# A change to a kernel

A Trainium2 kernel in raw Bass. Each change is traced through the code before it is run; then its result is given, and at the end why.

## The inputs

From the reference program:

~~~python
D_MODEL = 1024
BATCH = 1
SEQ = 4096
DEPTH = 1
D_MIX = D_MODEL
D_POOL = D_MIX // 2
D_MLSTM = D_MIX - D_POOL
POOL_WINDOWS = (2, 4, 8, 16)
N_POOL_GROUPS = len(POOL_WINDOWS)
POOL_GROUP_DIM = D_POOL // N_POOL_GROUPS
N_HEADS = 4
HEAD_DIM = D_MLSTM // N_HEADS
CONV_WIDTH = 4
CHUNK = 128
EPS = 1e-6
OFF_U = 0
OFF_ZP = OFF_U + D_POOL
OFF_Q = OFF_ZP + D_POOL
OFF_K = OFF_Q + D_MLSTM
OFF_V = OFF_K + D_MLSTM
OFF_O = OFF_V + D_MLSTM
OFF_ZM = OFF_O + D_MLSTM
OFF_G = OFF_ZM + D_MLSTM
D_IN_PROJ = OFF_G + 2 * N_HEADS
kernel_name = "hymba_pool_mlstm_adaln_block"
_drawn_inputs = setup_inputs
def setup_inputs(seed: int = 0) -> dict:
    key = jax.random.key(seed)
    ks = jax.random.split(key, 16)
    nrm = jax.random.normal
    f32 = jnp.float32
    x = nrm(ks[0], (BATCH, SEQ, D_MODEL), f32)
    c = nrm(ks[1], (BATCH, D_MODEL), f32)
    norm_g = 1.0 + 0.02 * nrm(ks[2], (DEPTH, D_MODEL), f32)
    w_ada = 0.5 * D_MODEL ** -0.5 * nrm(ks[3], (DEPTH, D_MODEL, 3 * D_MODEL), f32)
    b_ada = 0.01 * nrm(ks[4], (DEPTH, 3 * D_MODEL), f32)
    w_in = D_MODEL ** -0.5 * nrm(ks[5], (DEPTH, D_MODEL, D_IN_PROJ), f32)
    b_igate = 0.1 * nrm(ks[6], (DEPTH, N_HEADS), f32)
    b_fgate = jnp.linspace(3.0, 6.0, N_HEADS, dtype=f32)[None, :] + 0.1 * nrm(ks[7], (DEPTH, N_HEADS), f32)
    b_gates = jnp.concatenate([b_igate, b_fgate], axis=-1)
    conv_w = 0.5 * nrm(ks[8], (DEPTH, CONV_WIDTH, 2 * D_MLSTM), f32)
    conv_b = 0.02 * nrm(ks[9], (DEPTH, 2 * D_MLSTM), f32)
    w_pool = POOL_GROUP_DIM ** -0.5 * nrm(ks[10], (DEPTH, N_POOL_GROUPS, POOL_GROUP_DIM, POOL_GROUP_DIM), f32)
    ls_pool = 1.0 + 0.1 * nrm(ks[11], (DEPTH, D_POOL), f32)
    mh_norm_g = 1.0 + 0.02 * nrm(ks[12], (DEPTH, D_MLSTM), f32)
    w_out = D_MIX ** -0.5 * nrm(ks[13], (DEPTH, D_MIX, D_MODEL), f32)
    final_g = 1.0 + 0.02 * nrm(ks[14], (D_MODEL,), f32)
    return {"x": x, "c": c, "norm_g": norm_g, "w_ada": w_ada, "b_ada": b_ada,
            "w_in": w_in, "b_gates": b_gates, "conv_w": conv_w, "conv_b": conv_b,
            "w_pool": w_pool, "ls_pool": ls_pool, "mh_norm_g": mh_norm_g,
            "w_out": w_out, "final_g": final_g}
def setup_inputs(seed=0):
    import zlib
    import numpy as np
    out = dict(_drawn_inputs(seed))
    spreads = {}
    factors = {'norm_g': 8.0,
     'b_ada': 8.0,
     'conv_b': 64.0,
     'ls_pool': 3.945,
     'mh_norm_g': 64.0,
     'final_g': 8.827,
     'conv_w': 3.968}
    for name, (base, spread) in spreads.items():
        noise = np.random.default_rng([zlib.crc32(name.encode()), seed]).standard_normal(out[name].shape)
        drawn = base * np.exp(spread * noise) if base else spread * noise
        out[name] = __import__('jax').numpy.asarray(drawn.astype(out[name].dtype))
    for name, factor in factors.items():
        out[name] = (out[name] * factor).astype(out[name].dtype)
    return out
~~~

## The kernel

This version passes the check below. Parts that the changes do not touch are left out, as marked.

~~~python
from contextlib import ExitStack
import numpy as np
import concourse.bass as bass
from concourse import mybir
F32 = mybir.dt.float32
F32R = mybir.dt.float32r
BF16 = mybir.dt.bfloat16
ALU = mybir.AluOpType
ACT = mybir.ActivationFunctionType
AX = mybir.AxisListType
P = 128
D = 1024
KT = D // P
SEQ = 4096
BLK = 512
NB = SEQ // BLK
NC = BLK // P
NH = 4
# ... lines 19 to 21 left out
OFF_U, OFF_ZP, OFF_Q, OFF_K, OFF_V, OFF_O, OFF_ZM, OFF_G = (512 * i for i in range(8))
# ... lines 23 to 26 left out
V_UNITS = KT
V_HELD = 4
UNITS = V_UNITS + 2 * 24
# ... lines 30 to 35 left out
SLOT = 1152
# ... lines 37 to 55 left out
OFFSET = {"q": OFF_Q, "k": OFF_K, "z": OFF_ZM, "o": OFF_O, "u": OFF_U, "zp": OFF_ZP}
def unit0(name, i):
    return V_UNITS + 2 * TILES.index((name, i))
U_UNITS = [unit0("u", g) + half for g in range(4) for half in range(2)]
RAW_UNITS = [m for m in range(UNITS) if m not in U_UNITS]
RAW_NO = {m: n for n, m in enumerate(RAW_UNITS)}
# ... lines 62 to 64 left out
FOLD_TILE = 7
def build(nc, x, c, norm_g, w_ada, b_ada, w_in, b_gates, conv_w, conv_b, w_pool, ls_pool, mh_norm_g,
          w_out, final_g, consts, out):
    ring_at, _ = nc.bump_sbuf(RING * SLOT * 4)
    wo_at, _ = nc.bump_sbuf(KT * D * 4)
    with ExitStack() as ctx:
        def sb(name, shape, dt=F32):
            return ctx.enter_context(nc.sbuf_tensor("sb_" + name, shape, dt))
        def bank(name):
            return ctx.enter_context(nc.psum_tensor("ps_" + name, [P, 512], F32))
        def sem(name):
            return ctx.enter_context(nc.semaphore(name))
        hT_hi, hT_lo = sb("hT_hi", [P, KT, BLK], F32R), sb("hT_lo", [P, KT, BLK], F32R)
        wo_hi = sb("wo_hi", [P, KT, D], F32R)
        wo_raw = nc.alloc_sbuf_tensor_at("sb_wo_raw", [P, KT, D], F32, offset=wo_at)
        wo_lo = nc.alloc_sbuf_tensor_at("sb_wo_lo", [P, KT, D], F32R, offset=wo_at)
        w_raw = nc.alloc_sbuf_tensor_at("sb_w_raw", [P, RING, SLOT], F32, offset=ring_at)
        w_split = nc.alloc_sbuf_tensor_at("sb_w_split", [P, RING, SLOT], F32R, offset=ring_at)
        w_hi, w_lo = w_split[:, :, 0:512], w_split[:, :, 512:1024]
        wv_hi, wv_lo = w_split[:, :, 0:WV], w_split[:, :, V_LO:V_LO + WV]
        w_kept = nc.dram_tensor("w_kept", [UNITS, P, SLOT], F32, kind="Internal").ap()
        mixp_hi, mixp_lo = sb("mixp_hi", [P, NH, BLK], F32R), sb("mixp_lo", [P, NH, BLK], F32R)
        mixm_hi, mixm_lo = sb("mixm_hi", [P, 2, NH, P], F32R), sb("mixm_lo", [P, 2, NH, P], F32R)
        qT, kT, oz = sb("qT", [P, NH, BLK]), sb("kT", [P, NH, BLK]), sb("oz", [P, NH, BLK])
        v = sb("v", [P, NC, NH, P + 1])
        shifted = sb("shifted", [P, 2, HALO + BLK])
        acc_cv = sb("acc_cv", [P, HALO + BLK])
        tanh = sb("tanh", [P, BLK])
        halo_qk, halo_u = sb("halo_qk", [P, 8, CW - 1]), sb("halo_u", [P, NH, HALO])
        silu_zp = sb("silu_zp", [P, BLK])
        dmat = sb("dmat", [P, NH, P])
        q_in = sb("q_in", [P, NH, P])
        k_w = sb("k_w", [P, NH, P])
        hm = sb("hm", [P, NH, P])
        cmem = sb("cmem", [P, NH, P + 1])
# ... lines 100 to 105 stand in the diff
        cst = sb("cst", [P, K_END])
        warm = sb("warm", [P, NH, 15])
        par = sb("par", [P, C_END])
        gain, shift = sb("gain", [P, KT]), sb("shift", [P, KT])
        silu_c = sb("silu_c", [P, KT])
        mg4, ls2 = sb("mg4", [P, NH]), sb("ls2", [P, NH])
        bg = sb("bg", [P, 8])
        ones = sb("ones", [P, 1])
        g_pre = sb("g_pre", [P, NC, 8])
        g_abs, g_e, lf = sb("g_abs", [P, 16]), sb("g_e", [P, 16]), sb("lf", [P, 16])
        b_cum = sb("b_cum", [P, 32])
        a_pad = sb("a_pad", [P, P])
        inter_row = silu_zp[0:16, 0:P]
        aT, cmax, mp_diag = silu_zp[0:16, 0:P], silu_zp[0:16, P:2 * P], silu_zp[0:16, 2 * P:2 * P + 16]
        diag = sb("diag", [P, 16])
        m_prev, m_last = sb("m_prev", [P, 20]), sb("m_last", [P, 16])
        mp_col = sb("mp_col", [16, 1])
        m_row = sb("m_row", [P, P])
        m_wide, inter_wide = sb("m_wide", [P, NH, P], F32R), sb("inter_wide", [P, NH, P], F32R)
        chunk_sel = sb("chunk_sel", [P, NC], F32R)
        head_mask = sb("head_mask", [16, NH])
        expo = sb("expo", [P, 3, 16])
        row_sel = expo[:, 0, :]
        den, rden = sb("den", [P, NH]), sb("rden", [P, NH])
        h_sq, h_var, h_rs = sb("h_sq", [P, NH]), sb("h_var", [P, NH]), sb("h_rs", [P, NH])
        x_sq, x_var, x_rs = sb("x_sq", [P, 2]), sb("x_var", [P, 2]), sb("x_rs", [P, 2])
        o_sq, o_var, o_rs = sb("o_sq", [P, 2]), sb("o_var", [P, 2]), sb("o_rs", [P, 2])
# ... lines 133 to 140 left out
        fold_raw = [dmat[:, :, :].rearrange("p h t -> p (h t)"), x_in[:, 0, 0:512]]
# ... lines 142 to 149 left out
        wout_loaded = [sem(f"wout_loaded{k}") for k in range(KT)]
# ... lines 151 to 166 left out
        fold_loaded = [sem("fold_loaded0"), sem("fold_loaded1")]
        fold_T, fold_T_copied, fold_mm = sem("fold_T"), sem("fold_T_copied"), sem("fold_mm")
        fold_hi, fold_lo = sem("fold_hi"), sem("fold_lo")
        fold_kept = [sem("fold_kept0"), sem("fold_kept1")]
        y_ready = sem("y_ready")
        bro_full, bro_free = sem("bro_full"), sem("bro_free")
        sco_full, sco_free = sem("sco_full"), sem("sco_free")
# ... lines 174 to 181 left out
        y_hi, y_lo, m_hi, m_lo = sem("y_hi"), sem("y_lo"), sem("m_hi"), sem("m_lo")
        res_loaded = [sem("res_loaded0"), sem("res_loaded1")]
        stored = [sem("stored0"), sem("stored1")]
        o_sq_done, o_var_done, o_rs_done, o_ready = (
            sem("o_sq_done"), sem("o_var_done"), sem("o_rs_done"), sem("o_ready"))
# ... lines 187 to 189 left out
        w_in_v = w_in[0].rearrange("(k p) n -> p k n", p=P)
        w_ada_v = w_ada[0].rearrange("(k p) n -> p k n", p=P)
        ada_buf = [t[:, :, :].rearrange("p h (a n) -> p (h a) n", n=256) for t in (qT, kT, oz)]
        def reach(eng, sem, value):
            if not (isinstance(value, int) and value <= 0):
                eng.wait_ge(sem, value)
        def unit_used(eng, b, m):
            if m < V_UNITS - 1:
                eng.wait_ge(w_used, b * 31 + (m + 1))
            elif m == V_UNITS - 1:
                eng.wait_ge(v_done, b + 1)
            else:
                t, half = divmod(m - V_UNITS, 2)
                if half == 0:
# ... lines 204 to 220 left out
        def _(sp):
            def slot_free(b, m):
                before = range(UNITS) if m >= UNITS else range(m)
                same = [n for n in before if n % RING == m % UNITS % RING]
                if same:
                    unit_used(sp, b, same[-1])
            def kept_wait(m):
                sp.wait_ge(w_kept_done[m % RING], 16 * ([n for n in KEEP_ORDER if n % RING == m % RING].index(m) + 1))
            def load_raw(m, b=0):
                slot_free(b, m)
                if m - RING in (KEEP_FIRST if b == 0 else KEEP_SECOND):
                    kept_wait(m - RING)
                if m < V_UNITS:
                    src, dst = w_in_v[:, m, OFF_V:OFF_V + 512], w_raw[:, m % RING, V_LO:V_LO + 512]
                    sp.dma_start(w_raw[:, m % RING, V_LO + 512:V_LO + WV],
                                 w_in_v[:, m, OFF_G:OFF_G + 8]).then_inc(wg_loaded[m % RING], 16)
                else:
                    name, i = TILES[(m - V_UNITS) // 2]
                    half = (m - V_UNITS) % 2
                    off = OFFSET[name] + P * i
                    src = w_in_v[:, 4 * half:4 * half + 4, off:off + P]
                    dst = w_raw[:, m % RING, 512:1024].rearrange("p (k n) -> p k n", n=P)
                sp.dma_start(dst, src).then_inc(w_loaded[m % RING], 16)
            def keep_w(m, b=0):
                sp.wait_ge(w_lo_done, split_no(b, m) + 1)
                sp.dma_start(both(w_kept[m], m), both(w_split[:, m % RING, :], m).bitcast(F32)).then_inc(w_kept_done[m % RING], 16)
            def load_w(b, m):
                slot_free(b, m)
# ... lines 249 to 265 stand in the diff
                    sp.wait_ge(x_T, nb * PREPS + (2 * c - 2))
                elif c >= 2:
                    sp.wait_ge(par_ready, 1)
                    sp.wait_ge(x_sq_done, c - 1)
# ... lines 270 to 280 stand in the diff
            sp.wait_ge(rows_zeroed, 1)
            for at, src in ((C_NG, norm_g[0].rearrange("(t p) -> t p", p=P)), (C_C, c[0].rearrange("(t p) -> t p", p=P)),
                            (C_BA, b_ada[0].rearrange("(t p) -> t p", p=P)),
                            (C_CW, conv_w[0].rearrange("j (t p) -> (j t) p", p=P)),
                            (C_CB, conv_b[0].rearrange("(t p) -> t p", p=P)),
                            (C_LS, ls_pool[0].rearrange("(t p) -> t p", p=P)),
                            (C_MG, mh_norm_g[0].rearrange("(t p) -> t p", p=P))):
                sp.dma_start(rows[at:at + src.shape[0], :], src).then_inc(par_loaded, 16)
            def load_ada(g):
                if g == 11:
                    sp.wait_ge(gate_summed, 1)
                elif g >= 3:
                    sp.wait_ge(ada_used, g - 2)
                sp.dma_start(ada_buf[g % 3], w_ada_v[:, :, 256 * g:256 * g + 256]).then_inc(ada_loaded[g % 3], 16)
            def load_wout(k):
                sp.dma_start(wo_raw[:, k, :], w_out[0, P * k:P * k + P, :]).then_inc(wout_loaded[k], 16)
            for g in range(3):
                load_ada(g)
            load_x(0, 0, True)
            load_x(0, 1, True)
            for g in range(3, 8):
                load_ada(g)
                if g == 5:
                    load_x(0, 2, True)
                    load_x(0, 3, True)
            sp.dma_start(bg[:, :], b_gates[0].partition_broadcast(P)).then_inc(misc_loaded, 16)
            for m in range(4):
                load_raw(m)
            sp.dma_start(wpool[:, :, :], w_pool[0].rearrange("g c d -> c g d")).then_inc(misc_loaded, 16)
            for g in range(8, 11):
                load_ada(g)
            for m in range(4, RING):
                load_raw(m)
            load_ada(11)
            sp.dma_start(fg[:, :], final_g.partition_broadcast(P)).then_inc(fg_loaded, 16)
            def one_block(b, last, first=False, second=False):
                wout_units = {V_UNITS + 2 * k + 4: k for k in range(KT)} if first else {}
                if first:
                    keep_w(0)
                for m in range(RING, UNITS):
                    if first:
                        if m - RING + 1 in KEEP_FIRST:
                            keep_w(m - RING + 1)
                        if m in RAW_NO:
                            load_raw(m)
                        else:
                            f = U_UNITS.index(m)
                            if m - RING in KEEP_FIRST:
# ... lines 329 to 338 stand in the diff
                        if m in KEEP_SECOND:
                            load_raw(m, 1)
                        else:
                            if m - RING in KEEP_SECOND:
                                kept_wait(m - RING)
                            load_w(b, m)
                    else:
                        load_w(b, m)
                    if m in wout_units:
                        load_wout(wout_units[m])
                    if m == 46 and first:
                        sp.wait_ge(gate_bc, 1)
                        sp.wait_ge(fold_T, 2 * NH)
                    if m == (46 if first else 42) and not last:
                        load_x(b + 1, 0)
                        load_x(b + 1, 1)
                    if m == 50:
                        load_res(b, 0)
                        load_res(b, 1)
                if first:
                    for m in range(UNITS - RING + 1, UNITS):
                        if m in RAW_NO:
                            keep_w(m)
                    for m in range(UNITS - RING, UNITS):
                        if m in RAW_NO:
                            kept_wait(m)
                if not last:
# ... lines 366 to 381 left out
            for i in range(2):
                sp.wait_ge(stored[i], 16 * 2 * NB)
        @block.tensor
        def _(pe):
# ... lines 386 to 389 left out
            def prep(nb, p, src=x_in):
                c, half = p // 2, p % 2
                if half == 0:
# ... lines 393 to 395 left out
                for i in range(4):
                    k = 4 * half + i
# ... lines 398 to 401 left out
            pe.transpose(kv[0][:, 0:P], x_res[:, 0, 0:P], ident).then_inc(par_T, 1)
# ... lines 403 to 410 left out
            def gate_broadcast():
                pe.wait_ge(gate_summed, 4)
                pe.wait_ge(v_copied_act, 1)
                for n in range(KT):
                    dst = kv[n // 4][:, chunk(n % 4)]
                    pe.matmul(dst, col(par, C_BA + 2 * KT + n), ident, start=True, stop=False)
# ... lines 417 to 423 left out
            for p in range(2, PREPS):
                prep(0, p, x_in if p < 4 else x_res)
            pe.wait_ge(setup_done, 1)
            def one_block(b, last_block, first=False, second=False):
                def acc_wait(name, i):
                    t = TASK[name, i]
                    reach(pe, acc_free[t % 2], b * (TASKS // 2) + t // 2)
                    return acc[t % 2]
                def w_wait(m):
                    if (first and m in RAW_NO) or (second and m in KEEP_SECOND):
# ... lines 434 to 436 left out
                def tile(name, i):
                    dst = acc_wait(name, i)
                    for half in range(2):
                        m = unit0(name, i) + half
                        w_wait(m)
                        for k in range(4):
                            kk = 4 * half + k
                            last = split3(dst[:, :], w_hi[:, m % RING, chunk(k)], w_lo[:, m % RING, chunk(k)],
                                          hT_hi[:, kk, :], hT_lo[:, kk, :], kk == 0, kk == KT - 1)
                        if half == 0:
# ... lines 447 to 449 left out
                def bro_wait(u):
                    reach(pe, bro_free, b * B_USES + u)
                def v_part(k, chunks):
                    w_wait(k)
                    left, right = slice(0, 256), slice(256, WV)
                    for j in chunks:
                        st_hi, st_lo = hT_hi[:, k, chunk(j)], hT_lo[:, k, chunk(j)]
                        split3(v_left[j], st_hi, st_lo, wv_hi[:, k % RING, left], wv_lo[:, k % RING, left],
                               k == 0 and j % 2 == 0, k == KT - 1 and j % 2 == 1)
                        last = split3(v_right[j][:, 0:WV - 256], st_hi, st_lo, wv_hi[:, k % RING, right],
                                      wv_lo[:, k % RING, right], k == 0, k == KT - 1)
                    return last
                pe.wait_ge(h_lo, b * PREPS + PREPS // 2)
                reach(pe, c_done, b * NC)
                reach(pe, sco_free, b * S_USES)
# ... lines 465 to 468 left out
                for k in range(V_UNITS):
                    last = v_part(k, (2, 3) if k < V_HELD else range(NC))
                    last.then_inc(w_used if k < KT - 1 else v_done, 1)
                def fold_transposed(f):
# ... lines 473 to 476 left out
                    pe.wait_ge(fold_loaded[f % 2], 16 * (f // 2 + 1))
                    for i in range(4):
                        last = pe.transpose(num[0][:, chunk(i)], fold_raw[f % 2][:, chunk(i)], ident)
                    last.then_inc(fold_T, 1)
                def fold_product(f):
                    pe.wait_ge(fold_T_copied, f + 1)
                    if f:
                        pe.wait_ge(fold_lo, f)
# ... lines 485 to 487 left out
                for t, (name, i) in enumerate(TILES[:16]):
                    tile(name, i)
                    if t == 1 and first:
# ... lines 491 to 508 left out
                    if first and 0 <= t - FOLD_TILE - 1 < 2 * NH:
                        fold_product(t - FOLD_TILE - 1)
                    if first and 0 <= t - FOLD_TILE < 2 * NH:
                        fold_transposed(t - FOLD_TILE)
                def heads_to_scores(j):
# ... lines 514 to 518 left out
                    reach(pe, sco_free, b * S_USES + SCO["qk", j])
                    for h in range(NH):
                        last = pe.matmul(sco[:, chunk(h)], kT[:, h, chunk(j)], qT[:, h, chunk(j)], start=True, stop=True)
# ... lines 522 to 525 left out
                def keys_transposed(j):
                    if first and j == 0:
                        pe.wait_ge(wout_scaled, KT)
                    reach(pe, c_done, b * NC + j)
# ... lines 530 to 536 left out
                def numerator_and_update(j):
                    if first and j == 0:
                        pe.wait_ge(fold_lo, 2 * NH)
                    pe.wait_ge(sco_free, b * S_USES + (SCO["qk", j] + 1))
                    pe.wait_ge(bro_free, b * B_USES + (7 + 2 * j))
                    reach(pe, h_ready, b * NC + j)
# ... lines 543 to 562 left out
                    inter_rows(j)
                    tile("zp", j)
                    if j > 0:
                        hm_transposed(j - 1)
                    numerator_and_update(j)
                def out_m(i):
                    j, cols = i // 2, slice(512 * (i % 2), 512 * (i % 2) + 512)
                    dst = acc_wait("out", i)
                    if first and i == 0:
                        pe.wait_ge(wout_lo_done, KT)
                    if i % 2 == 0:
                        pe.wait_ge(m_lo, b * NC + (j + 1))
                    for h in range(NH):
                        split3(dst[:, :], mixm_hi[:, j % 2, h, :], mixm_lo[:, j % 2, h, :],
                               wo_hi[:, NH + h, cols], wo_lo[:, NH + h, cols], h == 0, False)
                def out_p(i):
                    j, cols = i // 2, slice(512 * (i % 2), 512 * (i % 2) + 512)
                    dst = acc[TASK["out", i] % 2]
                    if i == 0:
                        pe.wait_ge(y_lo, b * NH + NH)
                    for g in range(NH):
                        last = split3(dst[:, :], mixp_hi[:, g, chunk(j)], mixp_lo[:, g, chunk(j)],
                                      wo_hi[:, g, cols], wo_lo[:, g, cols], False, g == NH - 1)
                    last.then_inc(acc_full, 1)
                def prep_next(p):
                    if not last_block:
                        if p == 0:
# ... lines 590 to 598 stand in the diff
                    out_p(i)
                    if i == 1:
                        hm_transposed(3)
                    if i in (2, 4, 6):
                        prep_next(i)
                        prep_next(i + 1)
            one_block(0, False, True)
            for b in range(1, NB - 1):
                one_block(b, False, second=b == 1)
            one_block(NB - 1, True)
        @block.scalar
        def _(act):
            def split_w(m, b=0):
                if m not in (RAW_NO if b == 0 else KEEP_SECOND):
                    return
                act.wait_ge(w_loaded[m % RING], 16 * (b * SLOT_LOADS[m % RING] + m // RING + 1))
                if m < V_UNITS:
                    act.wait_ge(wg_loaded[m % RING], 16 * (m // RING + 1))
                hi, lo = halves(m)
                act.activation(w_split[:, m % RING, hi], w_raw[:, m % RING, lo], ACT.Copy).then_inc(w_hi_done, 1)
            def prep_sq(nb, c, src=x_in):
                act.wait_ge(x_loaded[c % 2], 16 * (nb * 2 + (c // 2 + 1)))
                act.activation(junk, src[:, c % 2, :], ACT.Square,
                               accum_out=x_sq[:, c % 2:c % 2 + 1]).then_inc(x_sq_done, 1)
            def prep_hi(nb, p):
                act.wait_ge(h_full, nb * PREPS + (p + 1))
                act.activation(hT_hi[:, 4 * (p % 2):4 * (p % 2) + 4, chunk(p // 2)], full[p % 2][:, :, :],
                               ACT.Copy).then_inc(h_hi, 1)
            act.wait_ge(par_ready, 1)
            act.activation(tanh[:, 0:KT], par[:, C_C:C_C + KT], ACT.Tanh, scale=0.5).then_inc(c_tanh, 1)
# ... lines 629 to 632 left out
            for c in range(2, NC):
                act.wait_ge(x_sq_done, c)
                act.wait_ge(x_var_done, c - 1)
                prep_sq(0, c, x_res)
# ... lines 637 to 643 left out
            def one_block(b, last_block, first=False, second=False):
# ... lines 645 to 648 left out
                def tanh_wait(n):
                    if n == 0:
                        act.wait_ge(x_sq_done, b * NC + NC)
                        reach(act, o_sq_done, b * NC)
# ... lines 653 to 655 left out
                        act.wait_ge(qk_ready, b * 8 + n)
                    else:
                        t = TASK[name, i]
                        act.wait_ge(acc_free[t % 2], b * (TASKS // 2) + (t // 2 + 1))
                def v_copy(n):
                    return act.activation(v[:, 2 * n:2 * n + 2, 0:2, 0:P],
                                          kv[n][:, :].rearrange("p (j h d) -> p j h d", h=2, d=P), ACT.Copy)
                if first:
                    for m in range(4, 12):
                        split_w(m)
                act.wait_ge(v_done, b + 1)
                v_copy(0)
                act.wait_ge(g_abs_done, b + 1)
                act.activation(g_e[:, :], g_abs[:, :], ACT.Exp, scale=-1.0).then_inc(g_exp_done, 1)
                act.wait_ge(g_exp_done, b + 1)
                act.activation(g_e[:, :], g_e[:, :], ACT.Ln, bias=1.0).then_inc(g_ln_done, 1)
                v_copy(1).then_inc(v_copied_act, 1)
                def inter_exponents():
                    act.wait_ge(m_ready, b + 1)
                    act.activation(inter_row, m_row[0:16, :], ACT.Exp, scale=-1.0,
                                   bias=mp_col[:, :]).then_inc(inter_row_ready, 1)
                def exponents():
                    act.wait_ge(expo_ready, b + 1)
                    act.activation(expo[:, :, :], expo[:, :, :], ACT.Exp, scale=-1.0).then_inc(expo_done, 1)
                def fold_turn(f):
                    act.wait_ge(fold_T, f + 1)
                    if f:
# ... lines 683 to 688 stand in the diff
                        act.wait_ge(fold_kept[f % 2], 32 * (f // 2))
                    act.activation(mixm_hi[:, f % 2, :, :], num[1][:, :].rearrange("p (k n) -> p k n", n=P),
# ... lines 691 to 696 stand in the diff
                    if name in "qk":
                        if t > 1:
                            act.wait_ge(shifted_free, b * 8 + (t - 1))
                        else:
                            reach(act, pooled_ready, b * NH)
                        act.activation(shifted[:, t % 2, HALO:], src[:, :], ACT.Copy).then_inc(free, 1)
                        if first or second:
                            split_w(m + 1, b)
                        act.wait_ge(conv_done, b * 8 + (t + 1))
                        tanh_wait(t)
                        act.activation(tanh[:, :], acc_cv[:, HALO:], ACT.Tanh, scale=0.5).then_inc(tanh_ready, 1)
                        if first and t > WOUT_TILE:
                            wout_high(t - WOUT_TILE - 1)
                    else:
                        tanh_wait(t)
                        if name == "z":
                            act.activation(tanh[:, :], src[:, :], ACT.Tanh, scale=0.5).then_inc(tanh_ready, 1)
                        else:
                            act.activation(tanh[:, :], src[:, :], ACT.Tanh, scale=0.5).then_inc(o_tanh, 1)
                            act.wait_ge(o_tanh, b * NH + (i + 1))
                            act.activation(tanh[:, :], tanh[:, :], ACT.Identity, scale=mg4[:, i:i + 1],
                                           bias=mg4[:, i:i + 1]).then_inc(tanh_ready, 1)
                        if first or second:
                            split_w(m + 1, b)
                        if first and t - WOUT_TILE - 1 < KT:
                            wout_high(t - WOUT_TILE - 1)
                    if t == 5:
                        inter_exponents()
                    if t == 8:
                        exponents()
                    if first and 0 <= t - FOLD_TILE - 1 < 2 * NH:
# ... lines 728 to 733 stand in the diff
                        last = act.activation(junk[:, chunk(h)], hm[:, h, :], ACT.Square, accum_out=h_sq[:, h:h + 1])
                    last.then_inc(h_sq_done, 1)
                def y_high(g):
                    act.wait_ge(y_ready, b * NH + (g + 1))
                    act.activation(mixp_hi[:, g, :], silu_zp[:, :], ACT.Copy).then_inc(y_hi, 1)
                def m_high(j):
# ... lines 740 to 745 stand in the diff
                    if j > 0:
                        squares(j - 1)
                    act.wait_ge(bro_free, b * B_USES + (6 + 2 * j))
                    act.activation(dmat[:, :, :], dmat[:, :, :], ACT.Exp, scale=-1.0).then_inc(d_exp, 1)
                    if first and m < UNITS:
                        split_w(m)
                    src, free = acc_wait("u", j)
                    if j > 0:
                        act.wait_ge(pooled_ready, b * NH + j)
                    else:
                        act.wait_ge(shifted_free, b * 8 + 8)
                    act.activation(shifted[:, 0, HALO:], src[:, :], ACT.Copy).then_inc(free, 1)
                    if first and m < UNITS:
                        split_w(m + 1)
                    if j > 0:
                        y_high(j - 1)
                    if j >= 2:
                        m_high(j - 2)
                    if first and m + 2 < UNITS:
                        split_w(m + 2)
                    reach(act, h_sq_done, b * NC + j)
                    if j >= 2 and not last_block:
                        prep_sq(b + 1, j - 2)
                        act.wait_ge(x_sq_done, (b + 1) * NC + (j - 1))
                    src, free = acc_wait("zp", j)
                    tanh_wait(16 + j)
                    act.activation(tanh[:, :], src[:, :], ACT.Tanh, scale=0.5).then_inc(tanh_ready, 1)
                    if first and m + 2 < UNITS:
                        split_w(m + 3)
                def out_sq(j):
# ... lines 776 to 779 left out
                    elif j < 3 and not last_block:
# ... lines 781 to 783 left out
                    act.activation(junk, x_res[:, j % 2, :], ACT.Square,
# ... lines 785 to 803 left out
        def _(pool):
# ... lines 805 to 830 left out
            def one_block(b, last_block, first=False, second=False):
                def h_rsqrt(j):
                    rsqrt(h_var_done, b * NC + (j + 1), h_rs[:, :], h_var[:, :], h_rs_done)
                if first:
# ... lines 835 to 839 left out
                for j in range(NC):
# ... lines 841 to 843 left out
                    for n in range(m, m + 4):
                        if first and n < UNITS:
# ... lines 846 to 849 left out
                for i in range(8):
# ... lines 851 to 855 left out
                    if i % 2:
                        j = i // 2
                        rsqrt(o_var_done, b * NC + (j + 1), o_rs[:, j % 2:j % 2 + 1], o_var[:, j % 2:j % 2 + 1], o_rs_done)
# ... lines 859 to 863 left out
        def _(dve):
# ... lines 865 to 874 left out
            def in_turn():
                reach(dve, *latest[0])
# ... lines 877 to 888 left out
            def prep_full(nb, p, first=False):
                in_turn()
                dve.wait_ge(x_T, nb * PREPS + (p + 1))
                if not first:
# ... lines 893 to 899 left out
            V.memset(x_res[:, 0, 0:P], 0.0).then_inc(rows_zeroed, 1)
# ... lines 901 to 921 left out
            step(V.scalar_tensor_tensor(silu_c[:, :], tanh[:, 0:KT], 1.0, par[:, C_C:C_C + KT], ALU.add, ALU.mult))
# ... lines 923 to 927 left out
            def weighted_sum(g, last_dst, mark):
# ... lines 929 to 932 left out
                for k in range(1, KT):
                    in_turn()
                    dst = buf[:, 0, :] if k < KT - 1 else last_dst
                    ins = V.scalar_tensor_tensor(dst, buf[:, k, :], silu_c[:, k:k + 1], buf[:, 0, :], ALU.mult, ALU.add)
                    if k < KT - 1:
# ... lines 938 to 947 left out
            for g in range(8):
# ... lines 949 to 951 left out
                if c_next is not None:
                    prep_var(0, c_next)
                    prep_scale(0, c_next, x_in if c_next < 2 else x_res)
            in_turn()
            dve.wait_ge(ada_used, 8)
            step(V.tensor_tensor(shift[:, :], kv[1][:, 0:KT], par[:, C_BA:C_BA + KT], ALU.add))
            step(V.tensor_tensor(gain[:, :], kv[1][:, KT:2 * KT], par[:, C_BA + KT:C_BA + 2 * KT], ALU.add))
            in_turn()
            step(V.scalar_tensor_tensor(gain[:, :], gain[:, :], 1.0, par[:, C_NG:C_NG + KT], ALU.add, ALU.mult))
# ... lines 961 to 986 left out
            def one_block(b, last_block, first=False):
# ... lines 988 to 995 left out
                if first:
                    for n in range(4):
                        sum_gate(n)
                else:
                    did(o_ready, b * NC)
# ... lines 1001 to 1071 left out
                                             head_mask[:, :].unsqueeze(2).broadcast_to([16, NH, P]), ALU.mult))
                    in_turn()
                    for src, wide in ((m_row[0:16, :], m_wide), (inter_row, inter_wide)):
                        for h in range(NH):
                            last = V.scalar_tensor_tensor(wide[LO_ROW:LO_ROW + 16, h, :], src, head_mask[:, h:h + 1],
                                                          wide[0:16, h, :].bitcast(F32), ALU.mult, ALU.subtract)
                    last.then_inc(rows_lo, 1)
                    did(rows_lo, b + 1)
                gates_read()
                for t, (name, i) in enumerate(TILES[:16]):
                    in_turn()
                    if name in "qk":
                        sh = shifted[:, t % 2, :]
                        tap = [par[:, C_CW + 8 * n + t:C_CW + 8 * n + t + 1] for n in range(CW)]
                        step(V.tensor_copy(sh[:, HALO - 3:HALO], halo_qk[:, t, :]))
                        dve.wait_ge(acc_free[t % 2], b * (TASKS // 2) + (t // 2 + 1))
                        step(V.tensor_scalar(acc_cv[:, HALO:], sh[:, HALO:], tap[3], par[:, C_CB + t:C_CB + t + 1],
                                             ALU.mult, ALU.add))
                        for n in (2, 1, 0):
                            in_turn()
                            ins = V.scalar_tensor_tensor(acc_cv[:, HALO:], sh[:, HALO - 3 + n:HALO - 3 + n + BLK], tap[n],
                                                         acc_cv[:, HALO:], ALU.mult, ALU.add)
                            if n:
                                step(ins)
                            else:
                                ins.then_inc(conv_done, 1)
                                did(conv_done, b * 8 + (t + 1))
# ... lines 1099 to 1104 stand in the diff
                    elif name == "z":
                        src, free = acc_wait(name, i)
                        dve.wait_ge(tanh_ready, b * TANHS + (t + 1))
                        V.scalar_tensor_tensor(oz[:, i, :], tanh[:, :], 1.0, src[:, :], ALU.add, ALU.mult).then_inc(free, 1)
                        did(free, b * (TASKS // 2) + (TASK[name, i] // 2 + 1))
                    else:
                        src, free = acc_wait(name, i)
                        dve.wait_ge(tanh_ready, b * TANHS + (t + 1))
                        V.tensor_tensor(oz[:, i, :], tanh[:, :], oz[:, i, :], ALU.mult).then_inc(free, 1)
                        did(free, b * (TASKS // 2) + (TASK[name, i] // 2 + 1))
                    if t == 0:
                        log_gates()
                    if t == 2:
                        running_max()
                    if t == 4:
                        maxima()
                    if t == 6:
                        exponents()
                    if t == 8:
                        wide_rows()
                    if first and t > WOUT_TILE and t - WOUT_TILE <= KT:
                        wout_low(t - WOUT_TILE - 1)
                    if first and 0 <= t - WOUT_TILE < KT:
                        wout_scale(t - WOUT_TILE)
                    if first and 0 <= t - FOLD_TILE - 1 < 2 * NH:
                        f = t - FOLD_TILE - 1
                        in_turn()
                        dve.wait_ge(fold_hi, f + 1)
                        V.tensor_tensor(mixm_lo[:, f % 2, :, :], num[1][:, :].rearrange("p (k n) -> p k n", n=P),
                                        mixm_hi[:, f % 2, :, :].bitcast(F32), ALU.subtract).then_inc(fold_lo, 1)
                        did(fold_lo, f + 1)
                if first:
# ... lines 1137 to 1195 left out
                def m_low(j):
                    in_turn()
                    dve.wait_ge(m_hi, b * NC + (j + 1))
                    V.tensor_tensor(mixm_lo[:, j % 2, :, :], oz[:, :, chunk(j)], mixm_hi[:, j % 2, :, :].bitcast(F32),
                                    ALU.subtract).then_inc(m_lo, 1)
                    did(m_lo, b * NC + (j + 1))
                def windows(g):
# ... lines 1203 to 1208 left out
                    for n in range(levels):
                        dst, lo, by = (shifted[:, 1, :], acc_cv[:, :])[n % 2], 2 ** (n + 1) - 1, 2 ** n
                        in_turn()
                        step(V.tensor_tensor(dst[:, lo:], src[:, lo:], src[:, lo - by:HALO + BLK - by], ALU.add))
# ... lines 1213 to 1215 left out
                    step(V.tensor_copy(halo_u[:, g, :], sh[:, BLK:]))
# ... lines 1217 to 1221 left out
                for j in range(NC):
# ... lines 1223 to 1244 left out
                    V.scalar_tensor_tensor(q_in[:, :, :], qT[:, :, chunk(j)], QK_SCALE,
# ... lines 1246 to 1256 left out
                        m_low(j - 2)
                    if j >= 2 and not last_block:
                        prep_var(b + 1, j - 2)
                    in_turn()
                    src, free = acc_wait("zp", j)
                    dve.wait_ge(tanh_ready, b * TANHS + (17 + j))
                    V.scalar_tensor_tensor(silu_zp[:, :], tanh[:, :], 1.0, src[:, :], ALU.add, ALU.mult).then_inc(free, 1)
                    did(free, b * (TASKS // 2) + (TASK["zp", j] // 2 + 1))
                    y_mixed(j)
                    if j > 0:
                        m_mixed(j - 1)
                    if j >= 2 and not last_block:
                        prep_scale(b + 1, j - 2)
                def add_residual(i):
                    j, s = i // 2, slice(512 * (i % 2), 512 * (i % 2) + 512)
                    in_turn()
                    src, free = acc_wait("out", i)
                    if i % 2 == 0:
                        dve.wait_ge(res_loaded[j % 2], 16 * (b * 2 + (j // 2 + 1)))
                    V.tensor_tensor(x_res[:, j % 2, s], src[:, :], x_res[:, j % 2, s], ALU.add).then_inc(free, 1)
                    did(free, b * (TASKS // 2) + (TASK["out", i] // 2 + 1))
                def out_var(j):
                    s = slice(j % 2, j % 2 + 1)
                    in_turn()
                    dve.wait_ge(o_sq_done, b * NC + (j + 1))
                    V.tensor_scalar(o_var[:, s], o_sq[:, s], 1.0 / D, EPS, ALU.mult, ALU.add).then_inc(o_var_done, 1)
                    did(o_var_done, b * NC + (j + 1))
# ... lines 1284 to 1290 stand in the diff
                step(V.memset(warm[:, :, :], 1.0))
                heads(3)
                update_c(3)
                head_var(3)
                y_low(3)
                head_norm(3)
                for i in range(8):
                    add_residual(i)
                    if i % 2 == 0 and not last_block:
                        prep_full(b + 1, i)
                        prep_full(b + 1, i + 1)
                    if i in (2, 4, 6):
                        out_norm(i // 2 - 1)
                    if i in (1, 3) and not last_block:
                        prep_var(b + 1, 2 + i // 2)
                    if i % 2:
                        out_var(i // 2)
                    if i == 1:
                        m_mixed(3)
                    if i in (1, 3):
                        m_low(2 + i // 2)
                    if i in (1, 3) and not last_block:
                        prep_scale(b + 1, 2 + i // 2)
                out_norm(3)
                assert count[0] == DVE_STEPS, count[0]
            one_block(0, False, True)
            for b in range(1, NB - 1):
# ... lines 1318 to 1337 left out
~~~

## The check

Each version is built for the chip and then run in the instruction-level simulator with its race detector on. The run must end, and the outputs must be finite and agree with the reference within bounds. A version can fail by a data race, a semaphore race, a deadlock, NaN or inf, wrong values, a read of memory that it has not written, or a refusal by the build. The simulator fills memory that was never written with NaN and refuses most reads of bytes that still belong to an earlier tile.

## Change 1, to the kernel above

~~~diff
--- before.py
+++ after.py
@@ -100,6 +100,7 @@
         x_in = sb("x_in", [P, 2, D])
         x_res = sb("x_res", [P, 2, D])
         full = [dmat, k_w]
+        normed = qT[:, :, :].rearrange("p (a h) n -> p a (h n)", a=2)
         junk = tanh[:, :].bitcast(BF16)
         fg = sb("fg", [P, D])
         wpool = q_in
@@ -249,17 +250,9 @@
                 n = m % UNITS
                 sp.dma_start(both(w_split[:, n % RING, :], m).bitcast(F32), both(w_kept[n], m)).then_inc(w_loaded[n % RING], 16)
             def load_fold(f):
-                if f >= 2:
-                    sp.wait_ge(fold_T, f - 1)
                 off = OFF_U + P * (f // 2)
                 sp.dma_start(fold_raw[f % 2].rearrange("p (k n) -> p k n", n=P),
                              w_in_v[:, 4 * (f % 2):4 * (f % 2) + 4, off:off + P]).then_inc(fold_loaded[f % 2], 16)
-            def keep_fold(f):
-                m = U_UNITS[f]
-                sp.wait_ge(fold_lo, f + 1)
-                for n, t in enumerate((mixm_hi, mixm_lo)):
-                    sp.dma_start(w_kept[m][:, 512 * n:512 * n + 512], t[:, f % 2, :, :].rearrange("p h t -> p (h t)").bitcast(F32)).then_inc(
-                        fold_kept[f % 2], 16)
             def load_x(nb, c, setup=False):
                 dst = x_in
                 if not setup:
@@ -270,11 +263,11 @@
                     dst = x_res
                 sp.dma_start(dst[:, c % 2, :], x[0, bass.ds(nb * BLK + c * P, P), :]).then_inc(x_loaded[c % 2], 16)
             def load_res(b, j):
-                reach(sp, stored[j % 2], 16 * (b * 2 + j // 2))
+                reach(sp, o_ready, b * NC + (j - 1))
                 sp.dma_start(x_res[:, j % 2, :], x[0, bass.ds(b * BLK + j * P, P), :]).then_inc(res_loaded[j % 2], 16)
             def store(b, j):
                 sp.wait_ge(o_ready, b * NC + (j + 1))
-                sp.dma_start(out[0, bass.ds(b * BLK + j * P, P), :], x_res[:, j % 2, :]).then_inc(stored[j % 2], 16)
+                sp.dma_start(out[0, bass.ds(b * BLK + j * P, P), :], normed[:, j % 2, :]).then_inc(stored[j % 2], 16)
             sp.dma_start(cst[:, :], consts[:, 0:K_END]).then_inc(cst_loaded, 16)
             sp.dma_start(warm[:, :, :].rearrange("p g n -> p (g n)"), consts[:, K_END:K_END + K_COR]).then_inc(misc_loaded, 16)
             rows = x_res[:, 0, 0:P]
@@ -329,10 +322,8 @@
                                 kept_wait(m - RING)
                             sp.wait_ge(fold_kept[f % 2], 32 * (f // 2 + 1))
                             load_w(b, m)
-                        if m - 26 in range(2 * KT) and m % 2 == 0:
-                            load_fold((m - 26) // 2)
-                        if m - 33 in range(2 * KT) and m % 2 == 1:
-                            keep_fold((m - 33) // 2)
+                        if m in (14, 16):
+                            load_fold((m - 14) // 2)
                     elif second:
                         if m - RING + 1 in KEEP_SECOND:
                             keep_w(m - RING + 1, 1)
@@ -590,9 +581,9 @@
                             pe.wait_ge(h_ready, b * NC + NC)
                         prep(b + 1, p)
                 out_m(0)
+                out_m(1)
                 prep_next(0)
                 prep_next(1)
-                out_m(1)
                 for i in range(8):
                     if i > 1:
                         out_m(i)
@@ -683,6 +674,16 @@
                         act.wait_ge(fold_mm, f)
                     act.activation(fold_turned[:, :, :], num[0][:, :].rearrange("p (k n) -> p k n", n=P),
                                    ACT.Copy).then_inc(fold_T_copied, 1)
+                def load_fold(f):
+                    off = OFF_U + P * (f // 2)
+                    act.dma_start(fold_raw[f % 2].rearrange("p (k n) -> p k n", n=P),
+                                  w_in_v[:, 4 * (f % 2):4 * (f % 2) + 4, off:off + P]).then_inc(fold_loaded[f % 2], 16)
+                def keep_fold(f):
+                    act.wait_ge(fold_lo, f + 1)
+                    for n, half in enumerate((mixm_hi, mixm_lo)):
+                        act.dma_start(w_kept[U_UNITS[f]][:, 512 * n:512 * n + 512],
+                                      half[:, f % 2, :, :].rearrange("p h t -> p (h t)").bitcast(F32)).then_inc(
+                            fold_kept[f % 2], 16)
                 def fold_high(f):
                     act.wait_ge(fold_mm, f + 1)
                     if f >= 2:
@@ -691,6 +692,8 @@
                                    ACT.Copy).then_inc(fold_hi, 1)
                 for t, (name, i) in enumerate(TILES[:16]):
                     m = V_UNITS + 2 * t + 4
+                    if first and 0 <= t - FOLD_TILE - 2 < 2 * NH:
+                        keep_fold(t - FOLD_TILE - 2)
                     if first or second:
                         split_w(m, b)
                     src, free = acc_wait(name, i)
@@ -728,6 +731,10 @@
                         fold_high(t - FOLD_TILE - 1)
                     if first and 0 <= t - FOLD_TILE < 2 * NH:
                         fold_turn(t - FOLD_TILE)
+                        if t - FOLD_TILE + 2 < 2 * NH:
+                            load_fold(t - FOLD_TILE + 2)
+                if first:
+                    keep_fold(2 * NH - 1)
                 def squares(j):
                     act.wait_ge(h_ready, b * NC + (j + 1))
                     for h in range(NH):
@@ -740,6 +747,8 @@
                     act.wait_ge(sco_free, b * S_USES + (SCO["hm", j] + 1))
                     if j >= 2:
                         act.wait_ge(acc_full, b * TASKS + (TASK["out", 2 * j - 3] + 1))
+                    elif first:
+                        act.wait_ge(fold_kept[j], 32 * NH)
                     act.activation(mixm_hi[:, j % 2, :, :], oz[:, :, chunk(j)], ACT.Copy).then_inc(m_hi, 1)
                 for j in range(NC):
                     m = unit0("u", j) + 4
@@ -1099,6 +1108,9 @@
                         V.tensor_copy(halo_qk[:, t, :], sh[:, HALO + BLK - 3:HALO + BLK]).then_inc(shifted_free, 1)
                         dve.wait_ge(tanh_ready, b * TANHS + (t + 1))
                         dve.wait_ge(conv_done, b * 8 + (t + 1))
+                        if t == 0:
+                            for i2 in range(2):
+                                reach(dve, stored[i2], 16 * 2 * b)
                         V.scalar_tensor_tensor((qT if name == "q" else kT)[:, i, :], tanh[:, :], 1.0, acc_cv[:, HALO:],
                                                ALU.add, ALU.mult).then_inc(qk_ready, 1)
                         did(qk_ready, b * 8 + (t + 1))
@@ -1284,7 +1296,8 @@
                 def out_norm(j):
                     in_turn()
                     dve.wait_ge(o_rs_done, b * NC + (j + 1))
-                    V.scalar_tensor_tensor(x_res[:, j % 2, :], x_res[:, j % 2, :], o_rs[:, j % 2:j % 2 + 1], fg[:, :],
+                    reach(dve, stored[j % 2], 16 * (b * 2 + j // 2))
+                    V.scalar_tensor_tensor(normed[:, j % 2, :], x_res[:, j % 2, :], o_rs[:, j % 2:j % 2 + 1], fg[:, :],
                                            ALU.mult, ALU.mult).then_inc(o_ready, 1)
                     did(o_ready, b * NC + (j + 1))
                 in_turn()
~~~

### Trace

**Step 1. The hunks in order.**
- `normed` is a [P, 2, 1024] view of `qT` ([P, 4, 512]).
- SP's `load_fold` loses its `fold_T` wait; SP's `keep_fold` goes.
- `load_res` waits on `o_ready` instead of `stored`; `store` reads `normed`.
- SP issues `load_fold(0)` and `(1)` at m = 14 and 16 (before: all eight from m = 26).
- PE runs `out_m(1)` before `prep_next(0)` and `(1)`.
- ACT gains `load_fold` (f = 2..7) and `keep_fold` (f = 0..7), using `fold_raw`, `mixm_hi/lo`, `w_kept`, `fold_loaded`, `fold_kept`.
- `m_high` for j = 0, 1 of block 0 waits on `fold_kept`.
- DVE waits on `stored` before the first `qT` write of a block and before each `out_norm`, which now writes `normed`.

**Step 2. Shape and legality.** `(a h) n -> a (h n)` with a = 2 merges two adjacent rows of 512, so each slot is 1024 contiguous fp32. `out_norm` has SBUF operands starting at partition 0. No storage is added. ACT may issue plain copies: the Trainium skill's DMA page lists ACT as an HWDGE issuer, and nothing here casts.

**Step 3. Does `normed` overwrite a live `qT`?** `out_norm(0)` runs at i = 2, after `add_residual(2)` took `acc_full` for task out 2. PE issued the j = 3 score matmuls, which read `qT`, before that task, and the skill says matmuls complete in order. The `q_in` read is DVE's own, earlier in the j loop. Nothing printed reads `qT` later in the block.

**Step 4. Next block's `qT` against the stores.** At t = 0 DVE waits for both `stored` at 32·b. Block 1 needs 32 each, two stores per slot from block 0. Later heads follow in DVE order. Within a block, `out_norm(2)` waits for `stored[0]` at 16(2b+1), which is store j = 0, and `out_norm(3)` likewise for slot 1. In block 1, `out_norm(0)` asks for 32, already met. Each store starts after the preceding one in its slot was awaited, so no two fills mix on one semaphore.

**Step 5. Can those waits lock with SP?** The store lines are left out (366 to 381). The old `load_res(b,2)` needed store 0 complete, so in the passing order store 0 stood ahead of it on SP. DVE's `add_residual(4)` needs that load, and precedes `out_norm(2)`. The same holds for slot 1. Stores 2 and 3 are not in the printed next-block loop. `slot_free` for m ≥ UNITS looks only at block b's units, so loads beside the stores do not wait for DVE's next block. No cycle appears.

**Step 6. `load_res` with `o_ready`.** For j = 2 it waits b·4+1, the end of `out_norm(0)`, the last reader of slot 0. For j = 0 of block 1 it waits 3, `out_norm(2)` of block 0. For j = 1 it waits 4. ACT's square is ordered through `o_sq_done`, the rsqrt and `o_rs_done`. In block 0 the values are -1 and 0, skipped; the old value was 0 too. The `x_res` slots are now free before the store lands, which is right since the store no longer reads them.

**Step 7. Fold loads on ACT.** At t = 7, `fold_turn(0)` waits `fold_T` ≥ 1, then `load_fold(2)` fills `fold_raw[0]`. At t = 12, `fold_turn(5)` waits 6, then `load_fold(7)` fills slot 1. Each follows the transposes that read its slot. `fold_loaded[0]` moves 16, 32, 48, 64 with one transfer outstanding. The index covers 2..7; SP does 0 and 1, so the removed `fold_T` wait is replaced.

**Step 8. Keeps on ACT.** `keep_fold(0)` comes at the start of t = 9 and waits `fold_lo` 1, made by DVE at t = 8. That needs `fold_hi` 1, from ACT at t = 8. `keep_fold(6)` at t = 15 needs DVE's t = 14; `keep_fold(7)` after the loop needs DVE's t = 15, fed by ACT's t = 15. `fold_high(2)` at t = 10 wants `fold_kept[0]` ≥ 32, from a keep issued at t = 9. SP waits from m = 40 (f = 0) to m = 53 (f = 7), after the weights of tiles 0 to 15 (units up to 39) are requested. At m = 46 SP wants `fold_T` 8, reached at PE's t = 14 with units 36 and 37. No loop closes.

**Step 9. `mixm` reuse.** Each parity gets four folds of two DMAs, 4·32 = 128 = `32 * NH`. `m_high(0)` and `(1)` wait that much, and `m_low` follows `m_hi`, so both halves are protected.

**Step 10. PE order.** `out_m(1)` reads `mixm` slot 0, covered by the `m_lo` wait of `out_m(0)`. `acc_wait("out", 1)` needs the other bank freed, by zp 3, which DVE frees inside its j loop. Does prep touch `acc[1]` with its group open? Prep's destination is in left-out lines; the `h_ready` wait at p = 0 points to banks that the heads read, not `acc`. `out_p` still raises `acc_full` in order.

**Step 11. The early fold loads.** At m = 14 SP writes `dmat`, which setup used as `full[0]`. RING is left out; m = 14 must reach the `range(RING, UNITS)` loop. `load_raw(14)` has waited for unit 14 - RING, whose `acc_full` follows PE's V work on chunks 2 and 3. That V work needs all of `hT`, hence the last `full` reads; the exact `h_lo` wait is in 465 to 468.

At m = 16 SP writes `x_in[:, 0, 0:512]`. Chunk 0 was consumed by the same preps. Is anything else in `x_in` then? SP waits `gate_bc` before `load_x(1, 0)` and `(1, 1)`, which suggests that the gate sums (4 × 256 = 1024 columns) stand in one `x_in` slot until `gate_broadcast`, apparently called after tile 1. The old load at m = 28 could be ordered behind it by slot reuse; m = 16 may not be. The destination of `sum_gate` is left out. If it is slot 1, the fold touches other bytes; if slot 0, this is a data race. Printed lines do not decide it.

**Step 12. Weighing.** The store path, the keeps and the `qT` alias close on printed waits. The riskiest access is the load into `x_in[:, 0, 0:512]` at m = 16; the preps' use is closed by `slot_free` in `load_raw`, while the place of the gate sums stays unseen. No certain fault is found. The forecast is that the version passes, with a data race on that load as the main alternative.

Verdict before the run: it passes the check (chance of passing: 70 in 100).

### Result

The version passed the check. It also gave the right result on a Trainium2 chip.

## Why change 1 passed

A near version failed with a data race:

~~~text
RaceCondition: Single-core race (core 0)
WRITE(sb_mixm_hi) without proper synchronization with prior op READ(sb_mixm_hi) that updates fold_kept0 to 112, but this WRITE only waited on fold_kept0 >= 96. The prior op is SDMA packets on HWDGE queue of Activation (qActDynamicHW) engines 0,1,2,3,4,5,6,7,8,9,10,11,12,13,14,15 (#18 on engine 0).
Prior Instruction I-11901 : ACT DMACopy wait:S[fold_lo]>=7 out=[dt.float32@w_kept_set+7667712:[[1152, 128], [1, 512]]] in=[dt.float32@sb_mixm_hi_set:[[1024, 128], [1, 512]]] queue=qActDynamicHW mode=Copy oob_is_err=True cce_op=AluOpType.bypass single_packet=False ant_dge_precooked=True  update:S[fold_kept0]+=16
[cut]
~~~

From that version to this one:

~~~diff
--- before.py
+++ after.py
@@ -748,4 +748,6 @@
                     if j >= 2:
                         act.wait_ge(acc_full, b * TASKS + (TASK["out", 2 * j - 3] + 1))
+                    elif first:
+                        act.wait_ge(fold_kept[j], 32 * NH)
                     act.activation(mixm_hi[:, j % 2, :, :], oz[:, :, chunk(j)], ACT.Copy).then_inc(m_hi, 1)
                 for j in range(NC):
~~~

The weakest place is the reuse of `mixm_hi` and `mixm_lo` after the last folded weights are copied out. `act.dma_start` in `keep_fold` only starts the copy, and ACT goes on to `m_high(0)`.

The near version's message shows this. The prior copy waits `fold_lo` ≥ 7, so f = 6, slot 0. Its target 7667712 is 52·128·1152, unit 52. It takes `fold_kept0` to 112, while the write had only 96 behind it. The writer is not named; likely it is the activation in `m_high(0)`.

The 96 comes from `fold_high(6)`, 32·3, and again from unit 48's load, which precedes `acc_wait("u", 2)`. The added `act.wait_ge(fold_kept[j], 32 * NH)` asks for 128: four folds, two copies each. Slot 1 was likely ordered already, since `m_high(1)` follows `acc_wait("u", 3)`, and unit 53's load waits 128 on `fold_kept[1]`.

The rule is from the skill's DMA page: the full completion count is what orders a transfer against later work.

In the earlier kernel SP issued these copies before the loads of units 48 and 49 on the same queue. That likely protected slot 0: the page says that within one queue of one SDMA engine a later descriptor's completion implies that earlier reads are finished.

The trace in hindsight. The forecast was right. Step 9 decided it: 4·32 = 128 per parity equals `32 * NH`, and the near version's message agrees, since the first of the last fold's two copies takes the count from 96 to 112. 

Step 9 did not see that slot 0 was the exposed one, and step 12 ranked the early fold load as riskiest instead. Step 5 rested on the left-out store lines, step 10 on prep's unseen destination, step 11 on the unseen RING and a guess at where the gate sums stand. The simulator pass leaves no race in these places under its detector, but does not say where the sums lie.

To carry over. When copies out of a reused buffer move to another engine's DMA queue, check that the buffer's next writer waits for the full count of the last copy, not the count that sufficed for the previous round.
